# A change to a kernel

A Trainium2 kernel in Tile. Each change is traced through the code before it is run; then its result is given, and at the end why.

## The inputs

From the reference program:

~~~python
D_MODEL = 1024
BATCH = 1
SEQ = 512
DEPTH = 1
CTX_LEN = 256
GRID_W = 64
CHUNK = 128
ROWS_PER_CHUNK = CHUNK // GRID_W
EPS = 1e-6
SSD_HEAD_DIM = 64
SSD_HEADS = D_MODEL // SSD_HEAD_DIM
SSD_WIDTH = SSD_HEADS * SSD_HEAD_DIM
SSD_GROUPS = 4
SSD_STATE = 128
SSD_CONV = 3
DT_MIN = 0.001
DT_MAX = 0.1
GN = SSD_GROUPS * SSD_STATE
N_XBC = SSD_WIDTH + 2 * GN
N_SCAN = N_XBC + 2 * SSD_HEADS
MLP_WIDTH = D_MODEL
MLP_GROUP_DIM = 128
MLP_GROUPS = MLP_WIDTH // MLP_GROUP_DIM
N_IN = N_SCAN + SSD_WIDTH + 2 * MLP_WIDTH + 2 * D_MODEL
N_EXPERTS = 16
EXPERT_FF = D_MODEL
CAPACITY_FACTOR = 2
kernel_name = 'hybrid_ssd_gmlp_ecmoe_dit_prefix'
_first_inputs = setup_inputs
_narrow_inputs = setup_inputs
~~~

The reference program's inputs, by name, type and shape:

~~~text
x: float32 [1, 512, 1024]
c: float32 [1, 1024]
ctx: float32 [1, 256, 1024]
c_ctx: float32 [1024]
ada_w: float32 [1, 1024, 6144]
ada_b: float32 [1, 6144]
norm1_w: float32 [1, 1024]
norm2_w: float32 [1, 1024]
w_in: float32 [1, 1024, 7200]
conv_w: float32 [1, 3, 2048]
conv_b: float32 [1, 2048]
dt_bias: float32 [1, 2, 16]
a_log: float32 [1, 2, 16]
d_skip: float32 [1, 16]
ssd_norm_w: float32 [1, 1024]
sgu_ln_w: float32 [1, 1024]
sgu_ln_b: float32 [1, 1024]
w_s: float32 [1, 8, 128, 128]
b_s: float32 [1, 8, 128]
w_pa: float32 [1, 1024, 1024]
w_pb: float32 [1, 1024, 1024]
w_o: float32 [1, 1024, 1024]
router_w: float32 [1, 1024, 16]
w_gate: float32 [1, 16, 1024, 1024]
w_up: float32 [1, 16, 1024, 1024]
w_down: float32 [1, 16, 1024, 1024]
final_norm_w: float32 [1024]
~~~

## The kernel

This version passes the check below. Parts that the changes do not touch are left out, as marked.

~~~python
from contextlib import ExitStack, nullcontext
import concourse.bass as bass
import concourse.tile as tile
from concourse import mybir
from concourse._compat import with_exitstack
F32 = mybir.dt.float32
F32R = mybir.dt.float32r
BF = mybir.dt.bfloat16
I32 = mybir.dt.int32
I16 = mybir.dt.int16
AF = mybir.ActivationFunctionType
OP = mybir.AluOpType
PSUM = bass.MemoryType.PSUM
DRAM = bass.MemoryType.DRAM
EPS = 1e-6
GELU_C = 0.7978845608028654
GELU_K = 0.044715
NT = 4
NK = 8
NG = 4
NE = 16
NF = 6
NW = 6
AHEAD = 3
SEGB, RBB, EB, GQB = 2, 2, 2, 1
LAST = ((0, 512), (512, 768), (768, 1024))
ONACT = (1, 3)
@with_exitstack
def tile_backbone(
    ctx: ExitStack,
    tc: tile.TileContext,
    x, c, ctx_tok, c_ctx, ada_w, ada_b, norm1_w, norm2_w, w_in, conv_w, conv_b, dt_bias, a_log,
    d_skip, ssd_norm_w, sgu_ln_w, sgu_ln_b, w_s, b_s, w_pa, w_pb, w_o, router_w,
    w_gate, w_up, w_down, final_norm_w, out,
):
    nc = tc.nc
    V, S, G, T = nc.vector, nc.scalar, nc.gpsimd, nc.tensor
    load = nc.sync.dma_start
    def dram(t, off, ap):
        return bass.AP(tensor=t.tensor, offset=t.offset + off, ap=ap)
    def row_bc(t, off=0, n=1024):
        return dram(t, off, [[0, 128], [1, n]])
    xr, outr = x.rearrange("b s d -> (b s) d"), out.rearrange("b s d -> (b s) d")
    cr = ctx_tok.rearrange("b s d -> (b s) d")
    W = w_in.rearrange("l k n -> (l k) n")
    ADA = ada_w.rearrange("l k n -> (l k) n")
    con = ctx.enter_context(tc.tile_pool(name="con", bufs=1))
    wp = ctx.enter_context(tc.tile_pool(name="wp", bufs=2))
    big = ctx.enter_context(tc.tile_pool(name="big", bufs=2))
    es_s = ExitStack()
    sp = es_s.enter_context(tc.tile_pool(name="sp", bufs=2))
    drp = ctx.enter_context(tc.tile_pool(name="drp", bufs=1, space=DRAM))
    es_mid, es_hl, es_xm, es_xmc = ExitStack(), ExitStack(), ExitStack(), ExitStack()
    mid = es_mid.enter_context(tc.tile_pool(name="mid", bufs=1, side="right"))
    hl = es_hl.enter_context(tc.tile_pool(name="hl", bufs=2, side="right"))
    xmp = es_xm.enter_context(tc.tile_pool(name="xmp", bufs=1, side="right"))
    xcp = es_xmc.enter_context(tc.tile_pool(name="xcp", bufs=1, side="right"))
    def wtile():
        return wp.tile([128, 2048], F32, name="w")
    def split(hi, lo, src, lo_eng=None):
        S.copy(hi, src)
        (lo_eng or V).tensor_sub(lo, src, hi.bitcast(F32))
    def wsplit(hi, lo, src, lo_eng=None):
        with tc.high_priority():
            split(hi, lo, src, lo_eng)
    jp = sp.tile([128, 128], I32, bufs=1)
    G.iota(jp, pattern=[[1, 128]], base=0, channel_multiplier=-1)
    ident = con.tile([128, 128], F32)
    V.tensor_scalar(ident, jp, 0.0, None, op0=OP.is_equal)
    vr = sp.tile([128, 128], F32, bufs=1)
    def rows(r0, t, off, n, way=nc.gpsimd):
        way.dma_start(vr[r0:r0 + n, :], dram(t, off, [[128, n], [1, 128]]))
# ... lines 73 to 76 left out
    xt = big.tile([128, NT, 1024], F32, name="F")
# ... lines 78 to 84 left out
    CW, CB, SNW, LNW, LNB = 40, 88, 104, 112, 120
    le = sp.tile([128, 128], F32, bufs=1)
    ge = sp.tile([128, 128], F32, bufs=1)
    lt = sp.tile([128, 128], F32, bufs=1)
    gt = sp.tile([128, 128], F32, bufs=1)
    ones = mid.tile([128, 128], F32)
    identr = mid.tile([128, 128], F32R)
# ... lines 92 to 97 left out
    jm = sp.tile([128, 32], I32, bufs=1)
    G.iota(jm, pattern=[[1, 32]], base=128, channel_multiplier=-1)
    V.tensor_scalar(jm, jm, 31, None, op0=OP.bitwise_and)
    sel32 = con.tile([128, 32], F32)
    V.tensor_scalar(sel32, jm, 0.0, None, op0=OP.is_equal)
    i16 = con.tile([16, 16], BF)
    V.tensor_scalar(i16, jm[:16, :16], 0.0, None, op0=OP.is_equal)
    alog = sp.tile([128, 32], F32, bufs=1)
    nc.gpsimd.dma_start(alog, row_bc(a_log, 0, 32))
    dtb = sp.tile([128, 1], F32, bufs=1)
    G.memset(dtb, 0.0)
    nc.gpsimd.dma_start(dtb[0:32, :], dram(dt_bias, 0, [[1, 32], [1, 1]]))
    dsk = sp.tile([128, NK], F32, bufs=1)
    dskr = sp.tile([128, 2 * NK], F32, bufs=1)
    nc.gpsimd.dma_start(dskr, row_bc(d_skip, 0, 2 * NK))
    for s in range(2):
        g = slice(64 * s, 64 * s + 64)
        G.tensor_copy(dsk[g, :], dskr[g, :].rearrange("p (k s) -> p s k", s=2)[:, s, :])
    def rsqrt(o, v, scr, n):
        a, y = scr
        V.tensor_scalar(a.bitcast(I32), v.bitcast(I32), 1, None, op0=OP.logical_shift_right)
        V.tensor_scalar(y.bitcast(I32), a.bitcast(I32), -1.0, float(0x5F3759DF), op0=OP.mult, op1=OP.add)
        V.tensor_mul(a, y, y)
        V.tensor_mul(a, a, v)
        V.scalar_tensor_tensor(a, a, -10.0 / 3, a, op0=OP.add, op1=OP.mult)
        V.scalar_tensor_tensor(y, a, 5.0, y, op0=OP.add, op1=OP.mult)
        V.tensor_mul(a, y, y)
        V.scalar_tensor_tensor(a, a, -0.5 * 0.375 ** 3, v, op0=OP.mult, op1=OP.mult)
        V.scalar_tensor_tensor(o, a, 1.5 * 0.375, y, op0=OP.add, op1=OP.mult)
    def conv(pl, pc, m, dl, dc):
        w0, w1, w2 = (hv[:, CW + 16 * k + m:CW + 16 * k + m + 1] for k in range(3))
        b = hv[:, CB + m:CB + m + 1]
        for p, k, d in ((pl, 512, dl), (pc, 256, dc)):
            if p is None:
                continue
            tm = sp.tile([128, 512], F32, name="tm")[:, :k]
            S.activation(tm, p, AF.Identity, bias=b, scale=w1)
            V.scalar_tensor_tensor(tm[:, 1:k], p[:, 0:k - 1], w0, tm[:, 1:k], op0=OP.mult, op1=OP.add)
            V.scalar_tensor_tensor(tm[:, 0:k - 1], p[:, 1:k], w2, tm[:, 0:k - 1], op0=OP.mult, op1=OP.add)
            S.activation(d, tm, AF.Tanh)
            V.scalar_tensor_tensor(d, d, 1.0, tm, op0=OP.add, op1=OP.mult)
    es_p = ExitStack()
    ps = es_p.enter_context(tc.tile_pool(name="ps", bufs=4, space=PSUM))
    def acc():
        return ps.tile([128, 512], F32, name="acc")
    def aux():
        return ps.tile([128, 512], F32, name="aux")
    with tc.tile_pool(name="st", bufs=2) as st:
        vc = mid.tile([128, 128], F32)
        hv = sp.tile([128, 128], F32, bufs=1)
        pv = aux()
        T.transpose(pv[:, :40], vr[:40, :], ident[:40, :40])
        V.tensor_copy(vc[:, :40], pv[:, :40])
        V.tensor_scalar(hv[:, :40], vc[:, :40], 0.5, None, op0=OP.mult)
        adc = sp.tile([128, NK], F32, bufs=1)
        V.tensor_scalar(adc, vc[:, 32:40], 1.0, None, op0=OP.add)
        scp = mid.tile([128, NK, 32], F32)
        V.memset(scp, 0.0)
        th = st.tile([128, 16], F32)
        S.activation(th, hv[:, 0:16], AF.Tanh)
        for s in range(2):
            V.scalar_tensor_tensor(scp[:, :, s], th[:, 8 * s:8 * s + 8], 1.0, hv[:, 8 * s:8 * s + 8],
                                   op0=OP.add, op1=OP.mult)
        aw, wr = {}, {}
        def load_ada(kt):
            aw[kt] = wtile() if kt % 2 else st.tile([128, 2048], F32, name="aw", bufs=1)
            a4 = aw[kt].rearrange("p (k s j) -> p k s j", k=NK, s=2)
            for s in range(2):
                load(a4[:, :, s, :], dram(ADA, s * 1024 + kt * 128, [[6144, 128], [6144 * 128, NK], [1, 128]]))
        def load_g0(kt):
            wr[kt] = st.tile([128, 512], F32, name="w0", bufs=AHEAD)
            r = slice(kt * 128, kt * 128 + 128)
            load(wr[kt][:, 0:256], W[r, 0:256])
            load(wr[kt][:, 256:384], W[r, 1024:1152])
            load(wr[kt][:, 384:512], W[r, 1536:1664])
        ct = st.tile([128, 4096], F32, bufs=1)
# ... lines 174 to 180 left out
        ss = st.tile([128, 6], F32)
        rr = st.tile([128, 6], F32)
        sc1 = st.tile([128, 6], F32)
        sc2 = st.tile([128, 6], F32)
        toks = [xt[:, t, :] for t in range(NT)] + [ct[:, t * 1024:(t + 1) * 1024] for t in range(2)]
        junk = st.tile([128, 1024], BF, bufs=1)
        for grp in ((0, 4), (4, 6)):
# ... lines 188 to 192 left out
            for t in range(*grp):
                if t in ONACT:
                    S.activation(toks[t], toks[t], AF.Copy, scale=rr[:, t:t + 1])
                else:
                    V.tensor_scalar(toks[t], toks[t], rr[:, t:t + 1], None, op0=OP.mult)
        mod = sp.tile([128, NK, 4], F32, bufs=1)
        def gemv(kt):
# ... lines 200 to 204 left out
            ar = st.tile([128, 256], F32, name="ar")
            V.tensor_copy(ar, p[:, :256])
            p = aux()
            for s in range(2):
                T.matmul(p[:, 2 * s:2 * s + 2], ar[:, s * 128:(s + 1) * 128], sel32[:, 0:2], start=True, stop=True)
            V.tensor_scalar(mod[:, kt, 0:2], p[:, 0:2], vc[:, 24 + kt:25 + kt], None, op0=OP.add)
            V.tensor_scalar(mod[:, kt, 2:4], p[:, 2:4], adc[:, kt:kt + 1], vc[:, 16 + kt:17 + kt],
                            op0=OP.add, op1=OP.mult)
            if kt + AHEAD < NK:
                load_ada(kt + AHEAD)
        gemv(0)
        xT = big.tile([128, NK, 512], F32, name="F")
        cT = ct[:, 2048:].rearrange("p (k t) -> p k t", k=NK)
        for kt in range(NK):
            p = aux()
            for t in range(NT):
                T.transpose(p[:, t * 128:(t + 1) * 128], xt[:, t, kt * 128:(kt + 1) * 128], ident)
            S.copy(xT[:, kt, :], p)
        for k2 in range(NK // 2):
            p = aux()
            for j in range(2):
                for t in range(2):
                    T.transpose(p[:, (2 * j + t) * 128:(2 * j + t + 1) * 128],
                                ct[:, t * 1024 + (2 * k2 + j) * 128:t * 1024 + (2 * k2 + j + 1) * 128], ident)
            V.tensor_copy(cT[:, 2 * k2:2 * k2 + 2, :], p)
        xmh = xmp.tile([128, NK, 512], F32R, name="xmh")
        xml = xmp.tile([128, NK, 512], F32R, name="xml")
        xch = xcp.tile([128, NK, 256], F32R)
        xcl = xcp.tile([128, NK, 256], F32R)
        acc0 = [acc() for _ in range(4)]
        accc = [aux() for _ in range(2)]
        cslot = [accc[0][:, 0:256], accc[1][:, 0:256], accc[0][:, 256:512]]
        def modulate(kt):
            if kt + AHEAD < NK:
                load_g0(kt + AHEAD)
            wh = hl.tile([128, 1024], F32R, name="wh")[:, :512]
            wl = hl.tile([128, 1024], F32R, name="wl")[:, :512]
            split(wh, wl, wr[kt])
            V.tensor_scalar(xT[:, kt, :], xT[:, kt, :], mod[:, kt, 2:3], mod[:, kt, 0:1], op0=OP.mult, op1=OP.add)
            split(xmh[:, kt, :], xml[:, kt, :], xT[:, kt, :])
            V.tensor_scalar(cT[:, kt, :], cT[:, kt, :], mod[:, kt, 3:4], mod[:, kt, 1:2], op0=OP.mult, op1=OP.add)
            split(xch[:, kt, :], xcl[:, kt, :], cT[:, kt, :])
            return wh, wl
        def project0(kt, wh, wl):
            st_, sp_ = kt == 0, kt == NK - 1
            for b in range(4):
                bs = slice(b * 128, (b + 1) * 128)
                T.matmul(acc0[b], wh[:, bs], xmh[:, kt, :], start=st_, stop=False)
                T.matmul(acc0[b], wh[:, bs], xml[:, kt, :], start=False, stop=False)
                T.matmul(acc0[b], wl[:, bs], xmh[:, kt, :], start=False, stop=sp_)
            for b in range(3):
                bs = slice(b * 128, (b + 1) * 128)
                first = st_ and b < 2
                T.matmul(cslot[b], wh[:, bs], xch[:, kt, :], start=first, stop=False, skip_group_check=True)
                T.matmul(cslot[b], wh[:, bs], xcl[:, kt, :], start=False, stop=False, skip_group_check=True)
                T.matmul(cslot[b], wl[:, bs], xch[:, kt, :], start=False, stop=sp_, skip_group_check=True)
        pv = aux()
        T.transpose(pv[:, :128], vr, ident)
        V.tensor_copy(vc[:, 40:], pv[:, 40:128])
# ... lines 264 to 273 left out
        y = big.tile([128, NK, 512], F32, name="F")
        grp = {}
        def new_group(g):
            grp[g] = dict(
                BT=sp.tile([128, 512], F32, name="BT"), CT=sp.tile([128, 512], F32, name="CT"),
                xk=sp.tile([128, NT, 256], F32, name="xk"), bk=sp.tile([128, NT, 128], F32, name="bk"),
                xck=sp.tile([128, 2, 256], F32, name="xck"), bck=sp.tile([128, 2, 128], F32, name="bck"))
            return grp[g]
        def to_tokens(src, csrc, dst, cdst):
            p = aux()
            for t in range(NT):
                T.transpose(p[:, t * 128:(t + 1) * 128], src[:, t * 128:(t + 1) * 128], ident)
            S.copy(dst, p.rearrange("p (t n) -> p t n", t=NT))
            p = aux()
            for t in range(2):
                T.transpose(p[:, t * 128:(t + 1) * 128], csrc[:, t * 128:(t + 1) * 128], ident)
            V.tensor_copy(cdst, p[:, :256].rearrange("p (t n) -> p t n", t=2))
        def finish(g, kind, pl, pc):
            d = grp[g]
            m = (2 * g, 2 * g + 1, 8 + g, 12 + g)[kind]
            dl = (y[:, 2 * g, :], y[:, 2 * g + 1, :], d["BT"], d["CT"])[kind]
            cx = sp.tile([128, 256], F32, name="cx") if kind < 3 else None
            conv(pl, pc, m, dl, cx)
            if kind < 2:
                cs = slice(kind * 128, kind * 128 + 128)
                to_tokens(dl, cx, d["xk"][:, :, cs], d["xck"][:, :, cs])
            elif kind == 2:
                to_tokens(dl, cx, d["bk"], d["bck"])
        new_group(0)
        for b in range(4):
            finish(0, b, acc0[b], cslot[b] if b < 3 else None)
    es_d = ExitStack()
    sd = es_d.enter_context(tc.tile_pool(name="sd", bufs=2))
    def hl_tile(a, b):
        return [hl.tile([128, 1024], F32R, name=n)[:, :a * b].rearrange("p (a b) -> p a b", a=a) for n in ("wh", "wl")]
    def block(p, wh, wl, rh, rl):
        for kt in range(NK):
            T.matmul(p, wh[:, kt, :], rh[:, kt, :], start=kt == 0, stop=False)
            T.matmul(p, wh[:, kt, :], rl[:, kt, :], start=False, stop=False)
            T.matmul(p, wl[:, kt, :], rh[:, kt, :], start=False, stop=kt == NK - 1)
    def w_cols(src, c0, n):
        return dram(src, c0, [[src.shape[1], 128], [128 * src.shape[1], NK], [1, n]])
    scr = sd.tile([128, 2, 512], F32, name="seg", bufs=SEGB).rearrange("p a b -> p (a b)")
    dtw = scr[:, :256].rearrange("p (k n) -> p k n", k=NK)
    load(dtw, w_cols(W, 2048, 32))
    scr = sd.tile([128, 2, 512], F32, name="seg", bufs=SEGB).rearrange("p a b -> p (a b)")
    dth = scr[:, :768]
    for o, n, parts in ((0, 512, (xT,)), (512, 256, (xch.bitcast(F32), xcl.bitcast(F32)))):
        p = acc()[:, :n]
        ops = [(k, a) for k in (0, 4) for a in parts]
        for i, (k, a) in enumerate(ops):
            for q in range(4):
                T.matmul(p[32 * q:32 * q + 32, :], dtw[:, k + q, :], a[:, k + q, :],
                         start=i == 0, stop=i == len(ops) - 1)
        V.tensor_scalar(dth[:, o:o + n], p, dtb[:, 0:1], None, op0=OP.add)
    p = aux()
    for t in range(6):
        T.matmul(p[:, 32 * t:32 * t + 32], dth[:, 128 * t:128 * t + 128], sel32, start=True, stop=True)
    dt = sp.tile([128, 6, 32], F32, bufs=1)
    dA = sp.tile([128, 6, 32], F32, bufs=1)
    w2 = sp.tile([128, 6, 32], F32, bufs=1)
    cd = sp.tile([128, 6, 32], F32, bufs=1)
    cum = sp.tile([128, NT, 32], F32, bufs=1)
    scr = sd.tile([128, 2, 512], F32, name="seg", bufs=SEGB).rearrange("p a b -> p (a b)")
# ... lines 338 to 368 left out
    scr = sd.tile([128, 2, 512], F32, name="seg", bufs=SEGB)
    V.tensor_scalar(scr[:32, 0, :], p[:32, :], -1.0, None, op0=OP.mult)
    cumd = drp.tile([32, 512], F32)
    load(cumd, scr[:32, 0, :])
    def cum_rows(m):
        rf = sd.tile([128, 2, 512], F32, name="seg", bufs=SEGB)
        rb = sd.tile([128, 2, 512], F32, name="rb", bufs=RBB)
# ... lines 376 to 378 left out
        E = []
        for s in range(2):
            e = sd.tile([128, 512], F32, name=f"E{s}", bufs=EB)
# ... lines 382 to 387 left out
    def bc4(a, n):
        return a[:, :, :, None].to_broadcast([128, a.shape[1], 4, n])
    def ssd_group(g):
# ... lines 391 to 396 left out
        H = []
        for s in range(2):
            hs = slice(16 * s + 4 * g, 16 * s + 4 * g + 4)
            xw = sd.tile([128, NT, 256], F32, name="xw")
# ... lines 401 to 405 left out
            hin = sd.tile([128, NT, 256], F32, name="hin")
            H.append(hin)
            def cdb(t):
                return cd[:, t, hs, None].to_broadcast([128, 4, 64])
            def h4(a):
                return a.rearrange("p (h q) -> p h q", h=4)
            i0, o0 = (0, 1) if s == 0 else (1, 0)
            first = 0 if s == 0 else 3
            V.tensor_mul(h4(hin[:, first, :]), h4(p[:, i0, :]), cdb(4 + o0))
            V.tensor_add(hin[:, first, :], hin[:, first, :], p[:, o0, :])
            xw = sd.tile([128, NT, 256], F32, name="xw")
            t0 = 0 if s == 0 else 1
            G.tensor_mul(xw[:, 0:3].rearrange("p t (h q) -> p t h q", h=4),
                         d["xk"][:, t0:t0 + 3].rearrange("p t (h q) -> p t h q", h=4), bc4(w2[:, t0:t0 + 3, hs], 64))
            order = (0, 1, 2) if s == 0 else (3, 2, 1)
            p = None
            for k, t in enumerate(order):
                if k != 1:
                    p = aux().rearrange("p (t n) -> p t n", t=2)
                j = k % 2 if k < 2 else 0
                T.matmul(p[:, k % 2, :], d["bk"][:, t, :], xw[:, t - t0, :], start=True, stop=True)
                if k == 0:
                    continue
                for kk in ((0, 1) if k == 1 else (2,)):
                    tt = order[kk]
                    nx = tt + 1 if s == 0 else tt - 1
                    V.tensor_mul(h4(hin[:, nx, :]), h4(hin[:, tt, :]), cdb(tt))
                    V.tensor_add(hin[:, nx, :], hin[:, nx, :], p[:, kk % 2, :])
            yield
        cbm = []
        for s, mask in enumerate((le, ge)):
            q = sd.tile([128, 512], F32, name=f"cb{s}", bufs=1)
# ... lines 438 to 440 left out
        for b in range(2):
# ... lines 442 to 445 left out
            gq = sd.tile([128, 2, 512], F32, name="gq", bufs=GQB)
# ... lines 447 to 477 left out
    def steps(gen, n):
        for _ in range(n):
            next(gen, None)
    def group_weights():
        for g in range(1, NG):
            for part in range(2):
                w = wtile().rearrange("p (k n) -> p k n", k=NK)
                if part == 0:
                    load(w, w_cols(W, 256 * g, 256))
                else:
                    load(w[:, :, 0:128], w_cols(W, 1024 + 128 * g, 128))
                    load(w[:, :, 128:256], w_cols(W, 1536 + 128 * g, 128))
                for b in range(2):
                    wh, wl = hl_tile(NK, 128)
                    wsplit(wh, wl, w[:, :, b * 128:(b + 1) * 128], G if part and b else None)
                    yield g, 2 * part + b, wh, wl
    def ahead(gen):
        cur = next(gen)
        for n in gen:
            yield cur
            cur = n
        yield cur
    scans = ssd_group(0)
    for g, kind, wh, wl in ahead(group_weights()):
        if kind == 0:
            new_group(g)
        pl = acc()
        block(pl, wh, wl, xmh, xml)
        pc = None
        if kind < 3:
            pc = acc()[:, :256]
            block(pc, wh, wl, xch, xcl)
        finish(g, kind, pl, pc)
        steps(scans, 3)
        if kind == 3:
            steps(scans, 99)
            scans = ssd_group(g)
    def token_major(src, n0, lh, ll, evac, cuts):
        def weights():
            for c0, c1 in cuts:
                n = c1 - c0
                nk, half_ = 2048 // n, 1024 // n
                for k0 in range(0, NK, half_):
                    if k0 % nk == 0:
                        w = wtile().rearrange("p (k n) -> p k n", k=nk)
                        load(w, dram(src, n0 + c0 + 128 * k0 * src.shape[1],
                                     [[src.shape[1], 128], [128 * src.shape[1], nk], [1, n]]))
                    wh, wl = hl_tile(half_, n)
                    wsplit(wh, wl, w[:, k0 % nk:k0 % nk + half_, :])
                    yield c0, c1, k0, half_, wh, wl
        for c0, c1, k0, nk, wh, wl in ahead(weights()):
            if k0 == 0:
                pp = [acc()[:, :c1 - c0] for _ in range(NT)]
            for t in range(NT):
                for k in range(nk):
                    kt = k0 + k
                    a = slice(128 * t, 128 * t + 128)
                    T.matmul(pp[t], lh[:, kt, a], wh[:, k, :], start=kt == 0, stop=False)
                    T.matmul(pp[t], ll[:, kt, a], wh[:, k, :], start=False, stop=False)
                    T.matmul(pp[t], lh[:, kt, a], wl[:, k, :], start=False, stop=kt == NK - 1)
                if k0 + nk == NK:
                    evac(c0, c1, t, pp[t])
            yield c1 if k0 + nk == NK else None
    def gelu2(o, p, a):
        S.activation(a, p, AF.Square)
        V.scalar_tensor_tensor(a, a, 1.0 / GELU_K, p, op0=OP.add, op1=OP.mult)
        S.activation(o, a, AF.Tanh, scale=GELU_C * GELU_K)
        V.scalar_tensor_tensor(o, o, 1.0, p, op0=OP.add, op1=OP.mult)
    vt = big.tile([128, NT, 1024], F32, name="F")
    bn = sp.tile([128, NT, 2, 6], F32, bufs=1)
    def v_out(c0, c1, t, p):
        gelu2(vt[:, t, c0:c1], p, sp.tile([128, 512], F32, name="tm"))
        V.bn_stats(bn[:, t, c0 // 512, :], vt[:, t, c0:c1])
    for _ in token_major(W, 4128, xmh, xml, v_out, ((0, 512), (512, 1024))):
        steps(scans, 2)
    steps(scans, 99)
    mv = sp.tile([128, NT, 2], F32, bufs=1)
    r4 = sp.tile([128, 3, NT], F32, bufs=1)
    vv = sp.tile([128, NT], F32, bufs=1)
# ... lines 557 to 560 left out
    for t in range(NT):
        V.tensor_scalar(vt[:, t, :], vt[:, t, :], mv[:, t, 0:1], r4[:, 0, t:t + 1], op0=OP.subtract, op1=OP.mult)
    es_d.close()
    es_s.close()
    es_xmc.close()
    exw = [w_gate.rearrange("l e k n -> (l e k) n"), w_up.rearrange("l e k n -> (l e k) n"),
           w_down.rearrange("l e k n -> (l e k) n")]
    def expert_slots():
        while True:
            for _ in range(5):
                yield first()
            for _ in range(NW):
                yield etile()
            for _ in range(2):
                yield wtile()
            for _ in range(NF):
                yield ep.tile([128, 2048], F32, name="f", bufs=NF)
    def expert_pieces():
        slots = expert_slots()
        for pr in range(NE // 2):
# ... lines 581 to 584 left out
            for m, k, nk, c0, c1 in cuts:
                for e in (2 * pr, 2 * pr + 1):
                    w = next(slots)
                    w = w[:, :nk * (c1 - c0)]
                    off = (e * 1024 + k * 128) * 1024 + c0
                    if c1 - c0 == 1024:
                        load(w, dram(exw[m], off, [[2048, 128], [1, 2048]]))
                    else:
                        for kp in range(nk // 2):
                            load(w.rearrange("p (k i n) -> p k i n", i=2, k=nk // 2)[:, kp],
# ... lines 595 to 598 left out
    def fetch(n):
        while len(queue) < n:
            w = next(pieces, None)
            if w is None:
                return
            queue.append(w)
    def piece():
        fetch(1)
        w = queue.pop(0)
        fetch(6 + NW + NF)
        return w
    e0 = ctx.enter_context(tc.tile_pool(name="e0", bufs=5))
    def first():
        return e0.tile([128, 2048], F32, name="e")
    tabs, sums, stage = first(), first(), first()
    es_g = ExitStack()
    gp = es_g.enter_context(tc.tile_pool(name="gp", bufs=2))
    def tmp(name, n=512):
        return gp.tile([128, 512], F32, name=name)[:, :n]
    def R(name):
        return gp.tile([128, NK, 512], F32R, name=name, bufs=1)
    def cols(src, c0):
        w = None
        for m in range(NK):
            if m % 2 == 0:
                w = wtile().rearrange("p (k n) -> p k n", k=NK)
                load(w, w_cols(src, c0 + 128 * m, 256))
            wh, wl = hl_tile(NK, 128)
            wsplit(wh, wl, w[:, :, 128 * (m % 2):128 * (m % 2) + 128])
            yield m, wh, wl
    modd = drp.tile([4, 1024], F32)
    def modulation(i):
        a = sums[:, :1024]
        for k in range(NK):
# ... lines 633 to 635 left out
            if k == 0:
                V.tensor_scalar(a, w, sc, None, op0=OP.mult)
            else:
                V.scalar_tensor_tensor(a, w, sc, a, op0=OP.mult, op1=OP.add)
            yield
# ... lines 641 to 649 left out
    def modulations():
        for i in (2, 3, 4, 5):
            yield from modulation(i)
# ... lines 653 to 672 left out
    for m, wh, wl in ahead(cols(W, 3104)):
        pu = acc()
        block(pu, wh, wl, xmh, xml)
        ut = tmp("t2")
# ... lines 677 to 688 left out
    mb = big.tile([128, NK, 512], F32, name="F")
    def pairs(ga_, wa):
        for (m, gh, gl), w in zip(ga_, wa):
            yield m, True, gh, gl
            yield m, False, w[1], w[2]
    for m, is_gate, wh, wl in ahead(pairs(cols(W, 6176), cols(w_pb.rearrange("l k n -> (l k) n"), 0))):
        p = acc()
        if is_gate:
            block(p, wh, wl, xmh, xml)
            tb = tmp("t0")
            S.activation(tb, p, AF.Tanh, scale=0.5)
        else:
            block(p, wh, wl, sgh, sgl)
            V.scalar_tensor_tensor(mb[:, m, :], tb, 1.0, p, op0=OP.add, op1=OP.mult)
        steps(mods, 1)
    ga = gp.tile([128, NK, 512], F32, bufs=1)
    for m, wh, wl in ahead(cols(W, 2080)):
        pz = acc()
        block(pz, wh, wl, xmh, xml)
        a = tmp("t0")
# ... lines 709 to 712 left out
        if m % 2 == 0:
            S.activation(b, y[:, m, :], AF.Square)
        else:
            S.activation(a, y[:, m, :], AF.Square)
            G.tensor_add(b, b, a)
# ... lines 718 to 726 left out
    rh = gp.tile([128, 512], F32R, bufs=1)
    rl = gp.tile([128, 512], F32R, bufs=1)
    split(rh, rl, r2)
    for m, wh, wl in ahead(cols(W, 5152)):
        p = acc()
        block(p, wh, wl, xmh, xml)
        S.activation(ga[:, m, :], p, AF.Tanh, scale=0.5)
# ... lines 734 to 743 left out
    x2 = big.tile([128, NT, 1024], F32, name="F")
    for t in range(NT):
        load(x2[:, t, :], xr[t * 128:(t + 1) * 128, :])
    mgh = xmp.tile([128, NK, 512], F32R, name="xmh")
    mgl = xmp.tile([128, NK, 512], F32R, name="xml")
    for m, wh, wl in ahead(cols(w_pa.rearrange("l k n -> (l k) n"), 0)):
        p = acc()
        block(p, wh, wl, sdh, sdl)
        a = tmp("t0")
        V.scalar_tensor_tensor(a, ga[:, m, :], 1.0, p, op0=OP.add, op1=OP.mult)
        V.tensor_add(a, a, mb[:, m, :])
        split(mgh[:, m, :], mgl[:, m, :], a)
    es_g.close()
    rp = ctx.enter_context(tc.tile_pool(name="rp", bufs=1))
    ew = ctx.enter_context(tc.tile_pool(name="ew", bufs=NW))
    def etile():
        return ew.tile([128, 2048], F32, name="e")
    def half(name, n=512):
        return rp.tile([128, 512], F32, name=name)[:, :n]
    def full(name, bufs=1):
        return rp.tile([128, 1024], F32, name=name, bufs=bufs)
# ... lines 765 to 771 left out
    mcol = rp.tile([128, 32], F32, bufs=1)
    rw = mid.tile([128, 256], F32, name="rw").rearrange("p (k n) -> p k n", k=NK)
# ... lines 774 to 777 left out
    rwl = rp.tile([128, 2, 16], F32, bufs=1)
    lshift = rp.tile([128, 16], F32, bufs=1)
    def alternate(a, i):
        return a.rearrange("p (n i) -> p i n", i=2)[:, i, :]
    def router_weights():
        p = aux()
        for i in range(2):
            T.transpose(p[:, 12 * i:12 * i + 12], alternate(mrow[:12, 0:256], i), ident[:12, :12])
        T.transpose(p[:, 24:32], mrow[:8, 256:384], ident[:8, :8])
        V.tensor_copy(mcol[:, 0:24].rearrange("p (k i) -> p i k", i=2), p[:, 0:24].rearrange("p (i k) -> p i k", i=2))
        V.tensor_copy(mcol[:, 24:32], p[:, 24:32])
        V.scalar_tensor_tensor(mcol[:, 8:16], mcol[:, 8:16], 1.0, mcol[:, 16:24], op0=OP.add, op1=OP.mult)
    def router_shift():
        p = aux()
        for k in range(NK):
            g = slice(32 * (k % 4), 32 * (k % 4) + 32)
            T.matmul(p[g, 0:1], rw[:, k, :], mcol[:, k:k + 1], start=k < 4, stop=k > 3)
        a = half("t0", 1)
        V.tensor_copy(a, p[:, 0:1])
        p = aux()
        T.matmul(p[:, 0:16], a.to_broadcast([128, 128]), sel32[:, 0:16], start=True, stop=True)
        V.tensor_copy(lshift, p[:, 0:16])
        V.tensor_mul(rw, rw, mcol[:, 8:16, None].to_broadcast([128, NK, 32]))
    places = rp.tile([128, 64], I16, bufs=1)
    G.iota(places, pattern=[[1, 64]], base=1, channel_multiplier=0)
    h = big.tile([128, NT, 1024], F32, name="F")
    ssq = rp.tile([128, NT, 4], F32, bufs=1)
    def residual(c0, c1, t, p):
        for c in range(c0, c1, 256):
            nb, cs, ps_ = c // 256, slice(c, c + 256), slice(c - c0, c - c0 + 256)
            a = half(("t0", "ya")[t % 2], 256)
            V.tensor_mul(a, p[:, ps_], g1b[:, cs])
            V.tensor_add(h[:, t, cs], a, x2[:, t, cs])
            S.activation(a, h[:, t, cs], AF.Square, accum_out=ssq[:, t, nb:nb + 1])
    pl, pt = aux(), aux()
    def logits(nb):
        at = full("m1").rearrange("p (k n) -> p k n", k=2)
        for k in (2 * nb, 2 * nb + 1):
            p = aux()
            for t in range(NT):
                T.transpose(p[:, 128 * t:128 * t + 128], alternate(h[:, t, 256 * nb:256 * nb + 256], k % 2), ident)
            if k == NK - 1:
                V.tensor_copy(at[:, k % 2, :], p)
            else:
                S.copy(at[:, k % 2, :], p)
        for k in (2 * nb, 2 * nb + 1):
            if nb == 3:
                for t in range(NT):
                    T.matmul(pt[:, 16 * t:16 * t + 16], at[:, k % 2, 128 * t:128 * t + 128], rwl[:, k % 2, :],
                             start=False, stop=k == NK - 1, skip_group_check=True)
            else:
                g = slice(32 * (k % 4), 32 * (k % 4) + 32)
                T.matmul(pl[g, :], rw[:, k, :], at[:, k % 2, :], start=nb < 2, stop=k in (2, 3, 4, 5))
        if nb == 2:
            a = half("t0")
            S.copy(a, pl)
            for t in range(NT):
                T.matmul(pt[:, 16 * t:16 * t + 16], a[:, 128 * t:128 * t + 128], sel32[:, 0:16],
                         start=t == 0, stop=False, skip_group_check=True)
    done = 0
    for i, end in enumerate(token_major(w_o.rearrange("l k n -> (l k) n"), 0, mgh, mgl, residual,
                                        ((0, 512), (512, 768), (768, 1024)))):
        if i == 0:
# ... lines 841 to 849 left out
        elif i > 3:
            while done < ready_:
                logits(done)
                done += 1
        ready_ = end // 256 if end else done
    while done < 4:
        logits(done)
        done += 1
    es_xm.close()
    es_hl.close()
    es_mid.close()
    ep = ctx.enter_context(tc.tile_pool(name="ep", bufs=2, side="right"))
    fetch(7 + NW + NF)
    aff = rp.tile([128, NT, 16], F32, name="aff")
    rst = rp.tile([128, 8, NT], F32, name="rst")
# ... lines 865 to 868 left out
    for t in range(NT):
        V.scalar_tensor_tensor(aff[:, t, :], pt[:, 16 * t:16 * t + 16], q[1][:, t:t + 1], lshift,
                               op0=OP.mult, op1=OP.add)
    def paired(a):
        return a.rearrange("p (n i) -> p i n", i=2)
    def tiled(a):
        return a.rearrange("p (i n) -> p i n", i=2)
    def bc16(a):
        return a[:, :, None].to_broadcast([128, NT, 16])
    V.tensor_reduce(q[4], aff, axis=mybir.AxisListType.X, op=OP.max)
    V.tensor_sub(aff, aff, bc16(q[4]))
    def normed(t):
        tc.keep_in_program_order(S.activation(tiled(x2[:, t, :]), paired(h[:, t, :]), AF.Copy, scale=q[1][:, t:t + 1]))
# ... lines 882 to 889 left out
    V.scalar_tensor_tensor(av, aff[:, :, 0:2], 2.0 ** 100, q[6][:, :, None].to_broadcast([128, NT, 2]),
                           op0=OP.mult, op1=OP.mult)
    V.tensor_mul(aff, aff, bc16(q[6]))
    def matmul(*a, **k):
        return tc.keep_in_program_order(T.matmul(*a, **k))
    def transpose(*a):
        return tc.keep_in_program_order(T.transpose(*a))
    def block_of(k):
        return slice(512 * (k % 2) + 128 * (k // 2), 512 * (k % 2) + 128 * (k // 2) + 128)
    def places_in(o, ks):
        n = ks.shape[1]
        V.tensor_tensor(o.rearrange("p t (e s) -> p t e s", e=2), ks[:, :, :, None].to_broadcast([128, n, 2, 64]),
                        places[:, None, None, :].to_broadcast([128, n, 2, 64]), op=OP.is_equal)
    idle_ = acc()
    for i in range(3):
        matmul(idle_[:, :256], ident, g1b[:, :256], start=True, stop=True)
    rows_ = [acc() for _ in range(2)]
    for e in range(2):
        for t in range(NT):
            transpose(rows_[e][:, 128 * t:128 * t + 128], av[:, t, e:e + 1].to_broadcast([128, 128]), ident)
    p, scores = acc(), half("ya")[:16, :]
    for t in range(NT):
        transpose(p[:16, 128 * t:128 * t + 128], aff[:, t, :], ident)
    S.copy(scores, p[:16, :])
    for i in range(3):
        matmul(idle_[:, :256], ident, g1b[:, :256], start=True, stop=True)
    junk = half("t0").bitcast(BF)[:, :512]
    ot = ep.tile([128, NT, 128], F32, name="ot", bufs=2)
    pp = [aux() for _ in range(2)]
    for t in range(NT):
        for e in range(2):
            V.scalar_tensor_tensor(junk, rows_[e], av[:, t, e:e + 1], before[:, 384 - 128 * t:896 - 128 * t],
                                   op0=OP.subtract, op1=OP.is_gt, accum_out=rank[:, t, e:e + 1])
        places_in(ot[:, t:t + 1, :], rank[:, t:t + 1, :])
        for k in range(NK):
            matmul(pp[k // 4][:, 128 * (k % 4):128 * (k % 4) + 128], x2[:, t, block_of(k)], ot[:, t, :],
                   start=t == 0 and k % 4 == 0, stop=t == NT - 1, skip_group_check=True)
    def modulate_tokens(xt_, k, p):
        S.activation(xt_[:, k, :], p[:, 128 * (k % 4):128 * (k % 4) + 128], AF.Identity, scale=mcol[:, 8 + k:9 + k],
                     bias=mcol[:, k:k + 1])
    def tokens():
        return full("m1").rearrange("p (k n) -> p k n", k=NK)
    xg = tokens()
    for k in range(NK):
        modulate_tokens(xg, k, pp[k // 4])
    es_p.close()
    pw = ctx.enter_context(tc.tile_pool(name="pw", bufs=2, space=PSUM))
    g2k = full("m0")
    load(g2k, modd[3:4, :].to_broadcast([128, 1024]))
    def pick(ks):
        ot = ep.tile([128, NT, 128], F32, name="ot", bufs=2)
        places_in(ot, ks)
        return ot
    p = pw.tile([128, 512], F32, name="x")
    for i in range(2):
        pw.tile([128, 512], F32, name=f"pd{i}", bufs=1)
    work = half("t1")[:16, :]
    best = mcol[:16, 16:24]
    V.max(best, scores)
    V.match_replace(work, best, scores, -1.0)
    for i in range(7):
        V.max(best, work)
        V.match_replace(work, best, work, -1.0)
    cc = half("t0")[:16, :].bitcast(BF)
    count, chosen = cc[:, :512], cc[:, 512:]
    V.tensor_scalar(chosen, work, 0.0, None, op0=OP.is_lt)
    V.tensor_tensor_scan(count, chosen, chosen, 0.0, op0=OP.add, op1=OP.max)
    slott = rp.tile([128, NT, 16], F32, bufs=1)
    def places_of():
        p = pw.tile([128, 512], F32, name="x")
        for k, a in enumerate((chosen, count)):
            for t in range(NT):
                matmul(p[:, 64 * k + 16 * t:64 * k + 16 * t + 16], a[:, 128 * t:128 * t + 128], i16,
                         start=True, stop=True)
        st_ = slott.rearrange("p t e -> p (t e)")
        S.copy(st_, p[:, :64])
        V.tensor_mul(st_, st_, p[:, 64:128])
    def route(pr, ot):
        p = pw.tile([128, 512], F32, name="x")
        for t in range(NT):
            matmul(p[:, 0:2], ot[:, t, :], aff[:, t, 2 * pr:2 * pr + 2], start=t == 0, stop=t == NT - 1)
        gi = ep.tile([128, 1], F32, name="gi")
        for e in range(2):
            V.tensor_scalar(gi[64 * e:64 * e + 64, :], p[64 * e:64 * e + 64, e:e + 1], 0.5, None, op0=OP.mult)
        p = pw.tile([128, 512], F32, name="x")
        for t in range(NT):
            transpose(p[:, 128 * t:128 * t + 128], ot[:, t, :], ident)
        oh = ep.tile([128, 512], F32R, name="ot", bufs=2)
        S.copy(oh, p)
        return oh, gi
    def channels(xt_, ot, hf):
        p = pw.tile([128, 512], F32, name=f"pg{hf}", bufs=1)
        for k in range(4 * hf, 4 * hf + 4):
            for t in range(NT):
                matmul(p[:, 128 * (k % 4):128 * (k % 4) + 128], x2[:, t, block_of(k)], ot[:, t, :],
                       start=t == 0, stop=t == NT - 1)
        for k in range(4 * hf, 4 * hf + 4):
            modulate_tokens(xt_, k, p)
    def project(name, op, between=lambda kt: None, kts=range(NK)):
        p = [pw.tile([128, 512], F32, name=f"{name}{hf}", bufs=1) for hf in range(2)]
        for kt in kts:
            w = [piece() for _ in range(2)] if kt % 2 == 0 else w
            for hf in range(2):
                for e in range(2):
                    matmul(p[hf][64 * e:64 * e + 64, :], op[:, kt, 64 * e:64 * e + 64],
                           w[e][:, kt % 2, 512 * hf:512 * hf + 512], start=kt == 0, stop=kt == NK - 1,
                           skip_group_check=len(kts) < NK)
            between(kt)
        return p
    fin = rp.tile([128, 8, NT], F32, name="rst")
    q = [fin[:, k, :] for k in range(8)]
    def halves_of(hi, lo, c0, a):
        split(hi, lo, a)
        return c0, hi, lo
    def four_banks():
        return [pw.tile([128, 512], F32, name="x") for _ in range(2)] + \
               [pw.tile([128, 512], F32, name=f"pd{i}", bufs=1) for i in range(2)]
    def to_their_tokens(oh, ys):
        for c0, hi, lo in ys:
            pp = four_banks()
            for t in range(NT):
                o = oh[:, 128 * t:128 * t + 128]
                matmul(pp[t], o, hi, start=True, stop=False)
                matmul(pp[t], o, lo, start=False, stop=True)
            for t in range(NT):
                V.tensor_add(h[:, t, c0:c0 + 512], h[:, t, c0:c0 + 512], pp[t])
            yield
    behind_ = iter(())
    def beside_gate(kt):
        if pr == 0 and kt == 6:
            places_of()
        if kt in (2, 5):
            steps(behind_, 1)
    for pr in range(NE // 2):
# ... lines 1024 to 1040 left out
        for hf in range(2):
            b = gs[hf]
            p = pw.tile([128, 512], F32, name="x")
# ... lines 1044 to 1047 left out
        if not last:
            channels(xg, ot, 1)
        def evac(name, c0, c1, pd):
            a = half(name, c1 - c0)
            V.scalar_tensor_tensor(a, pd, gi[:, 0:1], g2k[:, c0:c1], op0=OP.mult, op1=OP.mult)
            return a
        def rest(pd, c0, c1):
            w = [piece() for _ in range(2)]
            p = pd[c0 // 512][:, c0 % 512:c0 % 512 + c1 - c0]
            for kt in range(4, NK):
                for e in range(2):
                    matmul(p[64 * e:64 * e + 64, :], ht[:, kt, 64 * e:64 * e + 64], w[e][:, kt - 4, :], start=False,
                           stop=kt == NK - 1, skip_group_check=True)
            return evac("t0" if c0 < 768 else "t1", c0, c1, p)
        def add(i, t, p, c0, c1):
            hc, j = h[:, t, c0:c1], junk[:, 512 * (t % 2):512 * (t % 2) + c1 - c0]
            tc.keep_in_program_order(V.tensor_add(hc, hc, p))
            if i == 2 and t % 2:
                j = half("t0", c1 - c0)
                tc.keep_in_program_order(V.scalar_tensor_tensor(j, hc, 1.0, hc, op0=OP.mult, op1=OP.mult,
                                                                accum_out=q[i][:, t:t + 1]))
            else:
                tc.keep_in_program_order(S.activation(j, hc, AF.Square, accum_out=q[i][:, t:t + 1]))
        if last:
            junk = full("m1")
            pd = project("pd", ht, kts=range(4))
            a0, a1, a2 = LAST
            _, ah, al = halves_of(rp.tile([128, 512], F32R, name="t1"), rp.tile([128, 512], F32R, name="ya"), 0,
                                  rest(pd, *a0))
            b = rest(pd, *a1)
            y2 = ep.tile([128, 512], F32R, name="ot", bufs=2)
            _, bh, bl = halves_of(y2[:, 0:256], y2[:, 256:512], 512, b)
            pp = [pw.tile([128, 512], F32, name="x") for _ in range(2)] + \
                 [pw.tile([128, 512], F32, name=f"pu{hf}", bufs=1) for hf in range(2)]
            for t in range(NT):
                o = oh[:, 128 * t:128 * t + 128]
                matmul(pp[t], o, ah, start=True, stop=False)
                matmul(pp[t], o, al, start=False, stop=True)
            for t in range(NT):
                add(0, t, pp[t], *a0)
            c = rest(pd, *a2)
            pp = [pw.tile([128, 512], F32, name="x") for _ in range(2)]
            pp = [pp[t // 2][:, 256 * (t % 2):256 * (t % 2) + 256] for t in range(NT)]
            for t in range(NT):
                o = oh[:, 128 * t:128 * t + 128]
                matmul(pp[t], o, bh, start=True, stop=False)
                matmul(pp[t], o, bl, start=False, stop=True)
            pc = [pw.tile([128, 512], F32, name=n, bufs=1)[:, :256] for n in ("pu0", "pu1", "pd0", "pd1")]
            for t in range(NT):
                matmul(pc[t], oh[:, 128 * t:128 * t + 128].bitcast(F32), c, start=True, stop=True)
            fnw = [pw.tile([128, 512], F32, name=f"pg{hf}", bufs=1) for hf in range(2)]
# ... lines 1099 to 1101 left out
            for t in range(NT):
                add(1, t, pp[t], *a1)
            for t in range(NT):
                add(2, t, pc[t], *a2)
# ... lines 1106 to 1108 left out
            continue
        pd = project("pd", ht)
        ya = halves_of(rp.tile([128, 512], F32R, name="t1"), rp.tile([128, 512], F32R, name="ya"), 0,
                       evac("t0", 0, 512, pd[0]))
        y2 = rp.tile([128, 1024], F32R, name="m2", bufs=1)
        yb = halves_of(y2[:, :512], y2[:, 512:], 512, evac("t0", 512, 1024, pd[1]))
        behind_ = to_their_tokens(oh, (ya, yb))
    rsqrt(q[5], q[2], (q[6], q[7]), NT)
# ... lines 1117 to 1121 left out
_INS = ['x', 'c', 'ctx', 'c_ctx', 'ada_w', 'ada_b', 'norm1_w', 'norm2_w', 'w_in', 'conv_w', 'conv_b', 'dt_bias',
        'a_log', 'd_skip', 'ssd_norm_w', 'sgu_ln_w', 'sgu_ln_b', 'w_s', 'b_s', 'w_pa', 'w_pb', 'w_o', 'router_w',
        'w_gate', 'w_up', 'w_down', 'final_norm_w']
_OUTS = [((1, 512, 1024), 'float32')]
def kernel(**inputs):
    import numpy as _np
    import concourse.bacc as _bacc
    import concourse.tile as _tile
    from concourse import mybir as _mybir
    from concourse.bass_utils import run_bass_kernel_spmd as _run
    nc = _bacc.Bacc("TRN2", target_bir_lowering=False, num_devices=1)
    arrays, args = {}, []
    for name in _INS:
        a = _np.ascontiguousarray(inputs[name])
        arrays[f"in_{name}_dram"] = a
        args.append(nc.dram_tensor(f"in_{name}_dram", a.shape, _mybir.dt.from_np(a.dtype), kind="ExternalInput").ap())
    for i, (shape, dtype) in enumerate(_OUTS):
        dt = _mybir.dt.from_np(_np.dtype(dtype))
        args.append(nc.dram_tensor(f"out_{i}_dram", shape, dt, kind="ExternalOutput").ap())
# ... lines 1141 to 1146 left out
~~~

## The check

Each version is built for the chip and then run in the instruction-level simulator with its race detector on. The run must end, and the outputs must be finite and agree with the reference within bounds. A version can fail by a data race, a semaphore race, a deadlock, NaN or inf, wrong values, a read of memory that it has not written, or a refusal by the build. The simulator fills memory that was never written with NaN and refuses most reads of bytes that still belong to an earlier tile. Tile gives a tile its slot at its first write; tiles of one tag take their slots in the order in which the code first writes them, while other ready work may be reordered; a deadlock over slots is found when the kernel is built.

## Change 1, to the kernel above

~~~diff
--- before.py
+++ after.py
@@ -1,3 +1,4 @@
+import itertools
 from contextlib import ExitStack, nullcontext
 import concourse.bass as bass
 import concourse.tile as tile
@@ -136,12 +137,15 @@
             V.scalar_tensor_tensor(tm[:, 0:k - 1], p[:, 1:k], w2, tm[:, 0:k - 1], op0=OP.mult, op1=OP.add)
             S.activation(d, tm, AF.Tanh)
             V.scalar_tensor_tensor(d, d, 1.0, tm, op0=OP.add, op1=OP.mult)
-    es_p = ExitStack()
-    ps = es_p.enter_context(tc.tile_pool(name="ps", bufs=4, space=PSUM))
+    pw = ctx.enter_context(tc.tile_pool(name="pw", bufs=2, space=PSUM))
+    def bank(n):
+        return pw.tile([128, 512], F32, name=n, bufs=2 if n == "x" else 1)
+    accs = itertools.cycle(("pg0", "pg1", "pu0", "pu1"))
+    auxs = itertools.cycle(("x", "pd0", "x", "pd1"))
     def acc():
-        return ps.tile([128, 512], F32, name="acc")
+        return bank(next(accs))
     def aux():
-        return ps.tile([128, 512], F32, name="aux")
+        return bank(next(auxs))
     with tc.tile_pool(name="st", bufs=2) as st:
         vc = mid.tile([128, 128], F32)
         hv = sp.tile([128, 128], F32, bufs=1)
@@ -809,7 +813,8 @@
             V.tensor_mul(a, p[:, ps_], g1b[:, cs])
             V.tensor_add(h[:, t, cs], a, x2[:, t, cs])
             S.activation(a, h[:, t, cs], AF.Square, accum_out=ssq[:, t, nb:nb + 1])
-    pl, pt = aux(), aux()
+    pl, pt = bank("pd0"), bank("pd1")
+    auxs = itertools.cycle(("x",))
     def logits(nb):
         at = full("m1").rearrange("p (k n) -> p k n", k=2)
         for k in (2 * nb, 2 * nb + 1):
@@ -915,7 +920,7 @@
         matmul(idle_[:, :256], ident, g1b[:, :256], start=True, stop=True)
     junk = half("t0").bitcast(BF)[:, :512]
     ot = ep.tile([128, NT, 128], F32, name="ot", bufs=2)
-    pp = [aux() for _ in range(2)]
+    pp = [bank("pd0"), bank("pd1")]
     for t in range(NT):
         for e in range(2):
             V.scalar_tensor_tensor(junk, rows_[e], av[:, t, e:e + 1], before[:, 384 - 128 * t:896 - 128 * t],
@@ -932,17 +937,12 @@
     xg = tokens()
     for k in range(NK):
         modulate_tokens(xg, k, pp[k // 4])
-    es_p.close()
-    pw = ctx.enter_context(tc.tile_pool(name="pw", bufs=2, space=PSUM))
     g2k = full("m0")
     load(g2k, modd[3:4, :].to_broadcast([128, 1024]))
     def pick(ks):
         ot = ep.tile([128, NT, 128], F32, name="ot", bufs=2)
         places_in(ot, ks)
         return ot
-    p = pw.tile([128, 512], F32, name="x")
-    for i in range(2):
-        pw.tile([128, 512], F32, name=f"pd{i}", bufs=1)
     work = half("t1")[:16, :]
     best = mcol[:16, 16:24]
     V.max(best, scores)
~~~

### Trace

1. The hunks in order.
 - `import itertools` is added.
 - Pool `ps` (tags `acc` and `aux`, 4 slots each) is replaced by `pw`: tag `x` with 2 slots, and `pg0`, `pg1`, `pu0`, `pu1`, `pd0`, `pd1` with 1 slot each. `acc()` cycles over pg0, pg1, pu0, pu1. `aux()` cycles over x, pd0, x, pd1.
 - `pl, pt` become `bank("pd0"), bank("pd1")`, and `auxs` is rebound to a cycle of `x` only.
 - `pp` in the first token gather becomes `bank("pd0"), bank("pd1")`.
 - `es_p.close()`, the second opening of `pw`, and three placeholder tiles are removed.

2. Space. Each tile is `[128, 512]` F32, which is 2048 bytes per partition, one bank. The tags need 2 + 6 = 8 banks, and the Trainium skill gives PSUM 8 banks of 2 KiB per partition. The old pool also took 4 + 4 = 8. Exactly full, and it fits.

3. Names. Does `auxs = itertools.cycle(("x",))` reach `aux()`? Both assignments are in the body of `tile_backbone`, and `aux` reads the enclosing variable when called, so the rebinding takes effect. `pw` is now opened in `ctx` before the functions that use `pw.tile` late in the code. Its later calls use `name="x"` with the pool default of 2, and the others pass `bufs=1`, which agrees with `bank`. The removed `p` and `pd{i}` placeholders were never written, so they never took a slot. `es_p` has no other printed use.

4. `acc()` as a rotation. Formerly four slots under one tag; now four tags of one slot, visited in turn.
 - `acc0 = [acc() for _ in range(4)]` is the first use and takes pg0, pg1, pu0, pu1.
 - In `token_major`, `pp` takes four in a row. The next group's pg0 waits for `evac` of the corresponding old tile, which depends on nothing in the new group.
 - Late in the code, `idle_`, two `rows_` and `p` make four consecutive calls, hence four different tags. The second use of `idle_` does not meet another tile in its bank.
 This rotation holds.

5. `aux()` as a rotation. Old: any of four slots of one tag, so a tile that stays live only reduces the slots available to the others. New: a long-lived tile on `pd0` or `pd1` blocks every tile of that name that is first written after it, until its release. Which aux tiles live long? In the printed lines, `accc = [aux() for _ in range(2)]` is one pair; `pl, pt` is the other.

6. `pl, pt`. These use pd0 and pd1 explicitly, and after the rebinding `aux()` returns only x. In `logits` each `p = aux()` is transposed into, copied to `at`, and dropped, so two x slots suffice. `pl` ends at `S.copy(a, pl)` for nb = 2; `pt` ends with the `aff` loop. The later `pp` on pd0 and pd1 waits for those reads, and `pt`'s reads precede `x2` gathering without needing `pp`. No cycle here.

7. `accc`. The names must be counted; number aux calls from 0, with residue 0 = x, 1 = pd0, 2 = x, 3 = pd1.
 - #0 `pv = aux()`: x.
 - `gemv(0)`: the printed second `p = aux()`, and an earlier `p` that is read by `V.tensor_copy(ar, p[:, :256])` and comes from left-out lines. Taken as one aux call, they are #1 pd0 and #2 x.
 - The `xT` loop makes 8 calls, #3 to #10; the first is pd1, the last x.
 - The `cT` loop makes 4 calls, #11 to #14: pd1, x, pd0, x.
 - `accc`: #15 pd1 and #16 x.
 - The next `pv`: #17 pd0.
 Any other start still gives `accc` one x and one pd bank, since neighbours in the cycle always alternate.

8. How long is `accc` live? It is first written by `T.matmul(cslot[b], wh[:, bs], xch[:, kt, :], start=first, ...)` in `project0(0)`. It is written again by every `project0(kt)` up to `kt == NK - 1`, and read by `finish(0, b, acc0[b], cslot[b] if b < 3 else None)` after that. So its pd bank is held from `project0(0)` until after `project0(7)`.

9. Are there aux calls in that interval? `modulate(kt)` reads `mod[:, kt, 2:4]` and `mod[:, kt, 0:2]`, and only `gemv(kt)` writes them. `gemv(0)` is printed; `gemv(1)` to `gemv(7)` must stand in left-out lines 264 to 273, where the calls to `modulate` and `project0` also are. With two calls each: `gemv(1)` takes #18 x, #19 pd1; `gemv(2)` takes #20 x, #21 pd0; `gemv(3)` takes #22 x, #23 pd1; `gemv(5)` and `gemv(7)` also take pd1. If `gemv` made only one call, the alternation would still reach pd1 among seven calls.

10. Does that close a cycle? Question: can `gemv(3)` get pd1 once `project0(0)` has been written before it in the code? Tiles of one tag are first written in code order, so `accc[0]` gets pd1 first. The tile of `gemv(3)` waits for its release. That release needs `project0(7)` and the `finish` reads. `project0(3)` needs `modulate(3)`, which needs `mod[:, 3, :]`, which is read from the tile of `gemv(3)` itself. Reordering of other ready work cannot help, because the chain is by data and by slot. In the old pool the same tile took one of the two slots left over by `accc`.

11. Could the order be different? The cycle vanishes only if all of `gemv(1)` to `gemv(7)` precede `project0(0)` in code order. Those lines are left out. The printed pacing points the other way: `gemv(kt)` ends with `load_ada(kt + AHEAD)` and `modulate(kt)` begins with `load_g0(kt + AHEAD)`, both on the sync queue three ahead. `gemv(0)` also stands alone, ahead of the transposes. This suits a loop that interleaves `gemv(kt + 1)`, `modulate(kt + 1)` and `project0(kt)`. The `wh`/`wl` tags with two slots likewise require `modulate(2)` to wait for `project0(0)`. The interleaving is thus likely but not printed.

12. The x slots in that interval: `accc[1]` holds one of two, and the other serves the short-lived tiles in turn. `pv` on pd0 is copied at once. Only pd1 is stuck.

13. Remaining places. In `to_tokens` the two aux tiles are each copied and released. In the `hin` loop, `p` spans k = 0 and 1 only. The scan bodies in partly left-out `ssd_group` cannot be counted; a tile there does not feed `finish` of a later group by any printed line. In the expert loop the tags were already used this way, and the first `project("pd", ...)` waits for `modulate_tokens` to read the first `pp`, which depends on nothing later.

14. Weighing. Names, bank count and acc rotation close. The fixed aux cycle returns to the bank that `accc` keeps across the whole of group 0's projection, while that projection needs the intervening gemv results. If the calls interleave, the cycle is certain on every schedule and is met when the kernel is built. The forecast is a slot deadlock; the doubt is the unseen loop order.

Verdict before the run: it deadlocks (chance of passing: 23 in 100).

### Result

The version deadlocked.

~~~text
DeadlockException: Deadlock detected!
Tile pd1_415 (needed by I-416, InstMatmult from kernel.py::213) is waiting for a slot of tag 'pd1' (without tag= or offset=, a tile's tag is its name) of pool 'pw' (bufs=1); all of that tag's slots are held by pd1_311.
Tile ar_572 (needed by I-573, InstTensorCopy from kernel.py::210) is waiting for a slot of tag 'ar' (without tag= or offset=, a tile's tag is its name) of pool 'st' (bufs=2); all of that tag's slots are held by ar_413, ar_521.
Tile wh_579 (needed by I-581, InstTensorCopy from kernel.py::62) is waiting for a slot of tag 'wh' (without tag= or offset=, a tile's tag is its name) of pool 'hl' (bufs=2); all of that tag's slots are held by wh_481, wh_532.
Tile x_610 (needed by I-611, InstMatmult from kernel.py::208) is waiting for a slot of tag 'x' (without tag= or offset=, a tile's tag is its name) of pool 'pw' (bufs=2); all of that tag's slots are held by x_312, x_563.
Tile w_1055 (needed by I-1056, InstDMACopy from kernel.py::492) is waiting for a slot of tag 'w' (without tag= or offset=, a tile's tag is its name) of pool 'wp' (bufs=2); all of that tag's slots are held by w_474, w_888.
If the tiles on a line above must be live at the same time, raise bufs= for their tag or give some of them another tag.
  line 1141, in kernel: with _tile.TileContext(nc) as tc:
~~~

## Trying a fix

Steps 7 to 10 found this: pd1_311 is `accc[0]`, x_312 is `accc[1]`, and pd1_415 is the second tile of a `gemv`, likely already `gemv(1)`. The fixed `auxs` cycle sets it off. `accc` needs banks that no `aux()` call reaches until its last `finish` read.

~~~diff
--- before.py
+++ after.py
@@ -237,5 +237,6 @@
         xcl = xcp.tile([128, NK, 256], F32R)
         acc0 = [acc() for _ in range(4)]
-        accc = [aux() for _ in range(2)]
+        accc = [bank("pd0"), bank("pd1")]
+        auxs = itertools.cycle(("x",))
         cslot = [accc[0][:, 0:256], accc[1][:, 0:256], accc[0][:, 256:512]]
         def modulate(kt):
@@ -307,4 +308,5 @@
         for b in range(4):
             finish(0, b, acc0[b], cslot[b] if b < 3 else None)
+        auxs = itertools.cycle(("x", "pd0", "x", "pd1"))
     es_d = ExitStack()
     sd = es_d.enter_context(tc.tile_pool(name="sd", bufs=2))
~~~

`accc` keeps pd0 and pd1 while every `gemv` and `to_tokens` tile takes one of two x slots, as many as the old pool left beside `accc`. Each printed x tile is copied out without needing a later one. The banks stay at eight. The cycle returns only after group 0's last `finish`. The remaining risk is a long-lived `aux()` or `acc()` tile in the partly unprinted `ssd_group`, which this deadlock would have hidden. Chance of passing: 73 in 100.

The patched version passed the check.

The pass confirms the cause: with `accc` on pd0 and pd1 and the `gemv` tiles on x, the wait is gone and nothing in `ssd_group` deadlocked; the patched version was not run on a chip. The patch cures the fault. It gives up the four-bank rotation of `aux()` from `accc` through the last `finish` of group 0. The try's "likely already `gemv(1)`" is wrong: the call is `gemv(3)`. The numbers in the message count tiles and instructions in code order. Between `ar_521` and `wh_532` there is room for the rest of `gemv` and the four numbers of `load_g0`, but none for `load_ada`; between `ar_572` and `wh_579` there is room for neither load. By the two tests `kt + AHEAD < NK` these are `gemv(5)` before `modulate(4)` and `gemv(6)` before `modulate(5)`. `ar_413` is 108 before `ar_521`, two full rounds of `gemv`, `modulate` and `project0` at 54 numbers each, so it belongs to `gemv(3)`. No run tested either hunk alone.

## Why change 1 failed

Two rules decide it: tiles of one tag take slots in the order of their first writes, as the check states, and a slot is freed only after the last access to its tile. Before the change, tag `aux` had four slots: `accc` held two and the other two rotated among short-lived tiles. The build stops while instructions are being ordered, so no program exists.

The trace in hindsight. The forecast was right, and for the real cause. Steps 7 to 10 decided it. Step 12 is false: "Only pd1 is stuck." Both `x` slots are held too, by `x_312` and `x_563`, with `x_610` waiting. `pd1_415` comes right after `ar_413`, so it belongs to `gemv(3)`, the call that step 10 follows. `gemv(1)`, on `pd1` at #19, had the slot before `accc[0]`: tiles of one tag take slots in code order, and `accc[0]` keeps the bank until after `project0(7)`. Steps 7, 9 and 11 rested on left-out lines: the number of aux calls in `gemv` and the interleaving of the loop. The message settles both enough, since `gemv` tiles wait while `accc` is live. The patched version passed, so no second fault showed.

To carry over. When one tag with several slots becomes a fixed rotation of single-slot tags, find each tile that stays live across later calls of the same allocator, and check whether a tile that takes its name again, and is first written after it, leads to data which the long-lived tile's own completion needs.
